# A change to a kernel

A Trainium2 kernel in raw Bass. Each change is traced through the code before it is run; then its result is given, and at the end why.

## The inputs

From the reference program:

~~~python
D_MODEL = 1024
BATCH = 1
SEQ = 256
DEPTH = 2
DEC_BATCH = 8
DEC_SEQ = 1
PAST_LEN = 2048
PAGE_SIZE = 128
D_CONV = D_MODEL // 2
CONV_W = 3
RET_HEADS = 4
RET_DK = 128
RET_DV = 128
D_RET = RET_HEADS * RET_DK
RET_CHUNK = 128
ROPE_BASE = 10000.0
D_FF = 3584
N_EXPERTS = 8
TOP_K = 2
D_EXPERT = 3584
D_PLE = 256
EPS = 1e-6
N_IN = 3 * D_CONV + 4 * D_RET + 2 * D_MODEL
N_DENSE = (DEPTH + 1) // 2
N_MOE = DEPTH // 2
kernel_name = "hybrid_conv_retention_moe_decoder_step"
_drawn_inputs = setup_inputs
def setup_inputs(seed: int = 0) -> dict:
    key = jax.random.key(seed)
    ks = jax.random.split(key, 32)
    f32 = jnp.float32
    nrm = lambda k, shape, scale: jax.random.normal(k, shape, f32) * scale
    gain = lambda k, shape: 1.0 + 0.02 * jax.random.normal(k, shape, f32)
    return {
        "x_prompt": nrm(ks[0], (BATCH, SEQ, D_MODEL), 1.0),
        "x_sample": nrm(ks[1], (DEC_BATCH, DEC_SEQ, D_MODEL), 1.0),
        "state_conv": nrm(ks[2], (DEPTH, DEC_BATCH, CONV_W - 1, D_CONV), 1.0),
        "state_ret": nrm(ks[3], (DEPTH, DEC_BATCH, RET_HEADS, RET_DK, RET_DV), 0.1),
        "p_prompt": nrm(ks[4], (DEPTH, BATCH, SEQ, D_PLE), 1.0),
        "p_sample": nrm(ks[5], (DEPTH, DEC_BATCH, DEC_SEQ, D_PLE), 1.0),
        "norm_mix_g": gain(ks[6], (DEPTH, D_MODEL)),
        "w_in": nrm(ks[7], (DEPTH, D_MODEL, N_IN), D_MODEL ** -0.5),
        "conv_w": nrm(ks[8], (DEPTH, CONV_W, D_CONV), CONV_W ** -0.5),
        "w_conv_out": nrm(ks[9], (DEPTH, D_CONV, D_MODEL), D_CONV ** -0.5),
        "w_ret_out": nrm(ks[10], (DEPTH, RET_HEADS * RET_DV, D_MODEL), (RET_HEADS * RET_DV) ** -0.5),
        "w_o": nrm(ks[11], (DEPTH, D_MODEL, D_MODEL), D_MODEL ** -0.5),
        "norm_ffn_g": gain(ks[12], (DEPTH, D_MODEL)),
        "w_dense_gu": nrm(ks[13], (N_DENSE, D_MODEL, 2 * D_FF), D_MODEL ** -0.5),
        "w_dense_down": nrm(ks[14], (N_DENSE, D_FF, D_MODEL), D_FF ** -0.5),
        "w_router": nrm(ks[15], (N_MOE, D_MODEL, N_EXPERTS), D_MODEL ** -0.5),
        "w_exp_gu": nrm(ks[16], (N_MOE, N_EXPERTS, D_MODEL, 2 * D_EXPERT), D_MODEL ** -0.5),
        "w_exp_down": nrm(ks[17], (N_MOE, N_EXPERTS, D_EXPERT, D_MODEL), D_EXPERT ** -0.5),
        "norm_ple_g": gain(ks[18], (DEPTH, D_MODEL)),
        "w_ple": nrm(ks[19], (DEPTH, D_PLE, D_MODEL), D_PLE ** -0.5),
        "w_ple_gate": nrm(ks[20], (DEPTH, D_MODEL, D_MODEL), D_MODEL ** -0.5),
        "norm_final_g": gain(ks[21], (D_MODEL,)),
    }
def setup_inputs(seed=0):
    import zlib
    import numpy as np
    out = dict(_drawn_inputs(seed))
    spreads = {}
    factors = {'norm_ple_g': 5.186, 'norm_final_g': 2.73}
    for name, (base, spread) in spreads.items():
        noise = np.random.default_rng([zlib.crc32(name.encode()), seed]).standard_normal(out[name].shape)
        drawn = base * np.exp(spread * noise) if base else spread * noise
        out[name] = __import__('jax').numpy.asarray(drawn.astype(out[name].dtype))
    for name, factor in factors.items():
        out[name] = (out[name] * factor).astype(out[name].dtype)
    return out
~~~

## The kernel

This version passes the check below. Parts that the changes do not touch are left out, as marked.

~~~python
import numpy as np
import concourse.bass as bass
from concourse import mybir
from contextlib import ExitStack
D = 1024
SEQ = 256
NB = 8
T = SEQ + NB
KT = D // 128
DC = 512
NH = 4
DK = 128
# ... lines 13 to 15 left out
DEPTH = 2
# ... lines 17 to 25 left out
C_ID, C_ONE, C_CENT = 0, 128, 256
C_COS, C_SIN = 384, 384 + T
C_DEC = C_SIN + T
C_KD = C_DEC + NH * SEQ
C_EYE24 = C_KD + NH * 2
C_M1, C_M2 = C_EYE24 + 8, C_EYE24 + 9
# ... lines 32 to 35 left out
NCONST = C_SLOT + 1
NSMALL = 80 + DEPTH * 64 + 64
GAMMA = [1.0 - 2.0 ** (-5.0 - h) for h in range(NH)]
def constants():
# ... lines 40 to 46 left out
    ang = (pos[None, :] * inv[:, None]).astype(np.float32).astype(np.float64)
    c[:half, C_COS:C_COS + T] = np.cos(ang)
    c[half:, C_COS:C_COS + T] = np.cos(ang)
    c[:half, C_SIN:C_SIN + T] = np.sin(ang)
    c[half:, C_SIN:C_SIN + T] = -np.sin(ang)
    m = np.arange(128)[:, None]
    l = np.arange(SEQ)[None, :]
    s = DK ** -0.5
    for h in range(NH):
        lg = float(np.log(np.float32(GAMMA[h])))
        d = np.where(l >= m, np.exp(np.maximum(l - m, 0) * lg), 0.0) * s
# ... lines 58 to 66 stand in the diff
    c[:, C_SLOT] = 3 * TT + 1 + np.arange(128)
    c[:TT, C_ROW:C_ROW + 3] = t[:, None] + TT * np.arange(3)[None, :] + 1
    return c
def chunk_bases():
    b, at = [], 0
    for l in range(DEPTH):
# ... lines 73 to 99 left out
GAIN = {0: 0, 3: 8, 1: 16, 4: 24, 2: 32, 5: 40, 6: 48}
CONVW = 56
def program(nc, A, O):
# ... lines 103 to 106 left out
    with es:
        def sb(name, shape, dt=F32):
            return es.enter_context(nc.sbuf_tensor(name, shape, dt))
        def sem(name):
            return es.enter_context(nc.semaphore(name))
# ... lines 112 to 117 left out
        con = sb("con", [128, NCONST])
# ... lines 119 to 129 left out
        sq = sb("sq", [128, T])
        sacc = sb("sacc", [128, T])
        FR = 28 * T
        fr_at = nc.sbuf_usable_end - FR * 4
        fr_at -= fr_at % 32
        fr = nc.alloc_sbuf_tensor_at("fr", [128, FR], F32R, offset=fr_at)
        scr = nc.alloc_sbuf_tensor_at("scr", [128, 20 * T], F32, offset=fr_at + 8 * T * 4)
# ... lines 137 to 141 left out
        PS = es.enter_context(nc.psum_tensor("PS", [128, 8, 512], F32))
        ident = con[:, C_ID:C_ID + 128]
        ones = con[:, C_ONE:C_ONE + 128]
        centre = con[:, C_CENT:C_CENT + 128]
        cos = con[:, C_COS:C_COS + T]
# ... lines 147 to 154 stand in the diff
        row1 = con[0:TT, C_ROW:C_ROW + 3]
        slot1 = con[:, C_SLOT:C_SLOT + 1]
        zt = z[:, :].rearrange("p (t c) -> p t c", c=T)
        frt = fr[:, :].rearrange("p (t c) -> p t c", c=T)
# ... lines 159 to 166 left out
        praw = scr[:, 0:4 * T].rearrange("p (k t) -> p k t", k=4)
        CBt, CCt, CHt = zt[:, 0:4, :], zt[:, 4:8, :], zt[:, 8:12, :]
        Qt, Kt, Vt, Gt = zt[:, 12:16, :], zt[:, 16:20, :], zt[:, 20:24, :], zt[:, 24:28, :]
# ... lines 170 to 180 stand in the diff
        diag = scr[0:TT, 1056:2112].rearrange("p (n c) -> p n c", c=TT)
        frs = sb("frs", [128, 3, 3])
        FIN_AT = (0, 128, T - 128)
# ... lines 184 to 202 left out
        hsum = scr[0:TT, 960:960 + 3 * D].rearrange("p (t f) -> p t f", t=3)
# ... lines 204 to 209 left out
        sel = ph[0:TT, 0:2, :].rearrange("p a t -> p (a t)")[:, 0:384].rearrange("p (i s) -> p i s", i=3)
        selT = pl[:, 0, :]
        sgm, aam = z[:, z_skip:z_skip + 512], z[:, z_skip + 512:z_skip + 1024]
# ... lines 213 to 219 stand in the diff
        srs = sb("srs", [128, 1])
        passes = sb("passes", [1, 2], I32)
        gidx = sb("gidx", [128, 1], U32)
# ... lines 223 to 227 left out
        in_con, in_id, in_x = sem("in_con"), sem("in_id"), sem("in_x")
        in_small, in_p, p_lo = sem("in_small"), sem("in_p"), sem("p_lo")
        tile_ready, tile_taken = sem("tile_ready"), sem("tile_taken")
        idr_done, pad_done = sem("idr_done"), sem("pad_done")
# ... lines 232 to 239 left out
        rope_ready, bank3_ready, vT_ready, ktok_ready, vtok_ready = (
            sem("rope_ready"), sem("bank3_ready"), sem("vT_ready"), sem("ktok_ready"), sem("vtok_ready"))
        score_ready, sc_ready, so_ready, so_sent = (
            sem("score_ready"), sem("sc_ready"), sem("so_ready"), sem("so_sent"))
        kv_outer, s_new = sem("kv_outer"), sem("s_new")
        s_in = [sem("s_in0"), sem("s_in1")]
        s_sent = [sem("s_sent0"), sem("s_sent1")]
        o_ready, o_taken, os_taken, cent_ready, oc_ready, osq_ready, og_ready = (
            sem("o_ready"), sem("o_taken"), sem("os_taken"), sem("cent_ready"), sem("oc_ready"),
# ... lines 249 to 279 left out
        kv_zero = sem("kv_zero")
# ... lines 281 to 291 left out
        scrt = scr[:, :].rearrange("p (t c) -> p t c", c=T)
        def sq_tile(norm, j):
            return (pgt if norm in (0, 5) else scrt)[:, j, :]
        def xg_tile(j):
# ... lines 296 to 302 stand in the diff
            if norm in (3, 6):
                return x_ready, 8 * (norm // 3 - 1) + j + 1
            if norm == 0:
                return (in_x if j < 4 else in_x2), 16
            base = {1: TB[0]["o"], 2: TB[0]["down1"], 4: TB[1]["o"]}[norm]
            return tile_taken, base + j + 1
# ... lines 309 to 312 left out
        IN_BANK.update({TB[l]["o"] + i: 4 + i for l in range(DEPTH) for i in range(2)})
# ... lines 314 to 361 left out
        def _(sp):
# ... lines 363 to 370 left out
            for l in range(DEPTH):
                b = CB[l]
                win = rows(A["w_in"][l], 8)
                if l == 0:
                    for i in range(14):
                        if 2 <= i < RAW:
                            sp.wait_ge((raw_half2, raw_landed[0], raw_landed[1], raw_landed[3])[i - 2], 16)
                        if i == 2:
                            sp.dma_start(con[:, 0:256], A["constants"][:, 0:256]).then_inc(in_id, 16)
                        if i == 4:
                            sp.dma_start(con[:, 256:], A["constants"][:, 256:]).then_inc(in_con, 16)
# ... lines 382 to 447 left out
        def _(pool):
# ... lines 449 to 485 left out
            for l in range(DEPTH):
# ... lines 487 to 489 left out
                    pool.wait_ge(so_sent, 16 * l)
                def load_state(h):
# ... lines 492 to 498 stand in the diff
                pool.wait_ge(tile_taken, t["in"] + 12)
                if l > 0:
                    pool.wait_ge(y_conv, l)
                    pool.wait_ge(cbt_ready, l)
                pool.tensor_tensor(ub[:, :, 2:2 + SEQ], CCt[:, :, 0:SEQ], CHt[:, :, 0:SEQ], ALU.mult).then_inc(u_ready, 1)
                pool.tensor_tensor(us[:, :, :], CCt[:, :, SEQ:T], CHt[:, :, SEQ:T], ALU.mult).then_inc(u_ready, 1)
# ... lines 505 to 509 left out
                pool.tensor_copy(cbt[:, :, 0:2], ub[:, :, SEQ:SEQ + 2]).then_inc(pad_done, 1)
                pool.tensor_copy(new[:, :, :, 0], old[:, :, :, 1]).then_inc(pad_done, 1)
                pool.tensor_copy(new[:, :, :, 1], us[:, :, :]).then_inc(pad_done, 1)
                pool.wait_ge(pad_done, 1 + 3 * (l + 1))
                pool.nop().then_inc(cbt_ready, 1)
# ... lines 515 to 523 stand in the diff
                for h in range(NH):
                    r = 4 * l + h
                    pool.wait_ge(s_new, 2 * r + 2)
                    pool.dma_start(O["state_tiles"][l, h], St[r % 2]).then_inc(s_sent[r % 2], 16)
                    if h + 2 < NH:
# ... lines 529 to 532 left out
                pool.tensor_tensor(rtmp, Qt, Qt, ALU.mult).then_inc(osq_ready, 1)
                pool.wait_ge(gsilu_ready, l + 1)
                pool.tensor_tensor(Qt, Qt, Gt, ALU.mult).then_inc(og_ready, 1)
                pool.wait_ge(a_gated, 8 * (l + 1))
                for j in range(KT):
                    pool.wait_ge(tile_taken, t["ret"] + j + 1)
# ... lines 539 to 543 left out
            pool.memset(sq[:, :], 0.0).then_inc(zero_done, 1)
            pool.wait_ge(zero_done, 1)
            for c in range(4):
                pool.dma_start(yrow.rearrange("(p a) f -> p a f", p=98)[:, :, 256 * c:256 * c + 256],
                               sq[0:98, 0:256].unsqueeze(1).to_broadcast([98, 4, 256])).then_inc(yrow_out, 16)
# ... lines 549 to 582 left out
            pool.wait_ge(cout_sent, 16 * DEPTH)
            pool.wait_ge(so_sent, 16 * DEPTH)
            for i in range(2):
                pool.wait_ge(s_sent[i], 16 * 2 * DEPTH)
        def dense_act(act, cast, root, split_x):
            b, t = CB[0], TB[0]
            def pair(q, c, tile, turns=0):
                gb = ffn_tiles(q)[0]
                cast(c + AHEAD, turns)
                act.wait_ge(tile_taken, tile + 2 + 12 * turns)
                nc.scalar.activation(gb, gb, ACT.Silu).then_inc(f_silu, 1)
                cast(c + 1 + AHEAD, turns)
            def hi(q, pos, turns=0):
                act.wait_ge(f_act, 1 + q + 3 * turns)
                dst = frt[:, ds(turns * 6 + 2 * pos, 2), :]
                nc.scalar.activation(dst, ffn_tiles(q)[2], ACT.Copy).then_inc(f_hi, 1)
            for hf in range(2):
                c0 = b["ffn"] + 22 * hf
                t0 = t[f"gu{hf}"]
                if hf == 0:
                    cast(c0 + AHEAD)
                    root(1)
                    act.wait_ge(tile_taken, t0 + 2)
# ... lines 606 to 619 left out
        def ple_act(act, cast, root, split_x, square, l, turns=0):
# ... lines 621 to 626 left out
            def final_tile(j):
                act.wait_ge(*x_at(6, j))
                nc.scalar.activation(xg_tile(j), x[:, j, :], ACT.Copy,
                                     scale=vec[:, GAIN[6] + j:GAIN[6] + j + 1]).then_inc(xg_done, 1)
# ... lines 631 to 664 left out
        def moe_act(act, cast, root, split_x, square, take_pw):
# ... lines 666 to 680 left out
            nc.scalar.activation(rt[:, 0:3], PS[0:TT, 7, 24:27], ACT.Abs_reciprocal_sqrt, bias=epsb[0:TT, :],
                                 scale=1.0 / D).then_inc(route_act, 1)
# ... lines 683 to 711 left out
            def row_outputs(it):
                act.wait_ge(y_ready, it + 1)
                after(act, ys_sent, it * 16)
                for i in range(2):
                    nc.scalar.activation(ys[:, 512 * i:512 * i + 512], PS[:, i, :], ACT.Copy,
                                         scale=sgate[:, 0:1]).then_inc(ys_done, 1)
# ... lines 718 to 766 left out
            for i in range(2):
                act.wait_ge(*((y_ready, last + 1) if i else (y_left, 1)))
                nc.scalar.activation(yh[:, 512 * i:512 * i + 512], PS[:, i, :], ACT.Copy,
                                     scale=sgate[:, 0:1]).then_inc(yh_done, 1)
# ... lines 771 to 783 left out
        def _(act):
            def cast(c, turns=0):
# ... lines 786 to 788 left out
                nc.scalar.activation(whi[:, c % CAST, :], raw[:, c % RAW, :], ACT.Copy).then_inc(hi_done, 1)
            def split_x(norm, tiles=range(KT)):
                for j in tiles:
                    act.wait_ge(*x_at(norm, j))
                    nc.scalar.activation((ph2t if norm == 2 else xht)[:, j, :], x[:, j, :], ACT.Copy,
                                         scale=vec[:, GAIN[norm] + j:GAIN[norm] + j + 1]).then_inc(xh_ready, 1)
# ... lines 795 to 797 left out
            def root(norm):
# ... lines 799 to 802 left out
                nc.scalar.activation(sq_root[:, :], PS[:, 3, 0:T], ACT.Abs_reciprocal_sqrt, bias=epsb[:, :],
                                     scale=1.0 / D).then_inc(root_ready, 1)
            act.dma_start(small[:, :], A["small_tiles"]).then_inc(in_small, 16)
            act.wait_ge(eps_done, 1)
            nc.scalar.activation(sgate[:, :], epsb[:, :], ACT.Copy).then_inc(xh_ready, 1)
# ... lines 808 to 810 left out
            for c, landed in enumerate((raw_half, raw_half2)):
                act.wait_ge(landed, 16)
                nc.scalar.activation(whi[:, c, 0:1024], raw[:, c, 0:1024], ACT.Copy).then_inc(half_hi, 1)
            split_x(0, range(4, 8))
            for c in range(2):
                act.wait_ge(raw_landed[c], 16)
                nc.scalar.activation(whi[:, c, 1024:CH], raw[:, c, 1024:CH], ACT.Copy).then_inc(hi_done, 1)
# ... lines 818 to 820 left out
            nc.scalar.activation(idr[:, :], ident, ACT.Copy).then_inc(idr_done, 1)
            for l in range(DEPTH):
                b, t = CB[l], TB[l]
                mixn = NORM_OF["in", l]
                if l == 0:
                    cast(b["in"] + AHEAD)
# ... lines 827 to 843 stand in the diff
                    for n in (2 * s - 4, 2 * s - 3):
                        act.wait_ge(tile_taken, t["gate"] + n + 1)
# ... lines 846 to 868 stand in the diff
                    if s == 7:
                        act.wait_ge(var_ready, l + 1)
# ... lines 871 to 876 stand in the diff
                        for j in range(4 * s, 4 * s + 4):
                            p = t["conv"] + j
                            act.wait_ge(tile_ready, p + 1)
                            nc.scalar.activation(zt[:, j, :], PS[:, p % RING, 0:T], ACT.Copy).then_inc(tile_taken, 1)
# ... lines 881 to 884 left out
                    if s == 8:
                        act.wait_ge(r32, l + 1)
                        nc.scalar.activation(fr[:, 0:4 * T], Qt, ACT.Copy).then_inc(r_hi, 1)
# ... lines 888 to 891 left out
                def m_round(j):
                    act.wait_ge(m32, 8 * l + j + 1)
                    nc.scalar.activation(frt[:, 8 + j, :], zt[:, j, :], ACT.Copy).then_inc(m_hi, 1)
                def take_pw(j):
                    p = t["pw"] + j
                    act.wait_ge(tile_ready, p + 1)
                    nc.scalar.activation(zt[:, 20 + j, :], PS[:, pw_bank(p), 0:T], ACT.Copy).then_inc(tile_taken, 1)
# ... lines 899 to 902 left out
                for i in range(4):
                    cast(b["o"] + i + AHEAD)
                    if l == 1 and i == 0:
                        act.wait_ge(vtok_ready, 16)
                        nc.scalar.activation(wrh[:, :], wrr[:, :], ACT.Copy).then_inc(wr_hi, 1)
                    split_x(NORM_OF["ffn", l], range(max(2 * i - 1, 0), 2 * i + 1))
                split_x(NORM_OF["ffn", l], (7,))
                if l == 0:
                    dense_act(act, cast, root, split_x)
                    act.wait_ge(tile_taken, t["pw"])
# ... lines 913 to 922 left out
            nc.scalar.activation(frs[:, 0, :], PS[:, 1, 0:3], ACT.Abs_reciprocal_sqrt, bias=epsb[:, :],
                                 scale=1.0 / D).then_inc(root_ready, 1)
            act.wait_ge(frs_ready, 1)
            for i in range(3):
                act.wait_ge(finT_ready, 1)
                nc.scalar.activation(xtok[:, i, 0:512], PS[:, FIN_BANK[i][0], :], ACT.Copy,
                                     scale=frs[:, 1, i:i + 1]).then_inc(out_left, 1)
            act.wait_ge(out_left, 3)
            act.wait_ge(out_right, 3)
            act.dma_start(O["y_sample"][:, 0, :], xtok[128 - NB:128, 2, :]).then_inc(out_sent, 16)
        def dense_dve(dve, v, cast, recip, take, split_x):
# ... lines 934 to 948 left out
            def product(q, p, turns=0):
                gb, ub_, ab = ffn_tiles(q)
                dve.wait_ge(f_silu, q + 1 + 3 * turns)
                dve.wait_ge(tile_taken, p + 4 + 12 * turns)
                v.tensor_tensor(ab, gb, ub_, ALU.mult).then_inc(f_act, 1)
            def rest(q, pos, turns=0):
# ... lines 955 to 957 left out
                v.tensor_tensor(frt[:, ds(turns * 6 + 14 + 2 * pos, 2), :], ab,
                                frt[:, ds(turns * 6 + 2 * pos, 2), :].bitcast(F32), ALU.subtract).then_inc(f_lo, 1)
            for hf in range(2):
# ... lines 961 to 967 left out
                for i in range(8):
# ... lines 969 to 973 left out
                    v.tensor_tensor(x[:, i, :], PS[:, p % RING, 0:T], x[:, i, :], ALU.add).then_inc(tile_taken, 1)
# ... lines 975 to 1241 left out
        def _(dve):
# ... lines 1243 to 1252 left out
            def split_x(n8, norm, j):
# ... lines 1254 to 1258 left out
                v.scalar_tensor_tensor(lo[:, j, :], x[:, j, :], vec[:, GAIN[norm] + j:GAIN[norm] + j + 1],
                                       hi[:, j, :].bitcast(F32), ALU.mult, ALU.subtract).then_inc(xl_ready, 1)
# ... lines 1261 to 1274 left out
            def take(p, dst, in1, op=ALU.mult, turns12=0):
                dve.wait_ge(tile_ready, p + 1 + turns12)
                v.tensor_tensor(dst, PS[:, in_bank(p), 0:T], in1, op).then_inc(tile_taken, 1)
            v.memset(sq[:, :], 0.0).then_inc(warm_ready, 1)
            v.memset(epsb[:, :], EPS).then_inc(eps_done, 1)
            dve.nop().then_inc(tile_taken, 1)
# ... lines 1281 to 1286 left out
            def rest_half(c, hf):
# ... lines 1288 to 1292 left out
                v.tensor_tensor(wlo[:, c, cols], raw[:, c, cols], whi[:, c, cols].bitcast(F32),
                                ALU.subtract).then_inc(half_lo if hf == 0 else lo_done, 1)
# ... lines 1295 to 1307 left out
            for l in range(DEPTH):
                b, t = CB[l], TB[l]
                mixn = NORM_OF["in", l]
                def w_in(i):
# ... lines 1312 to 1319 left out
                    if l == 0 and i == 5:
                        dve.wait_ge(p_hi, 1)
                        v.tensor_tensor(pl[:, :, :], praw, ph[:, :, :].bitcast(F32), ALU.subtract).then_inc(p_lo, 1)
                def rope(X, half, n):
# ... lines 1324 to 1329 left out
                    else:
                        link(v.tensor_tensor(X, X, cos.unsqueeze(1).to_broadcast([128, 4, T]), ALU.mult))
                        v.tensor_tensor(X, X, rtmp, ALU.add).then_inc(rope_ready, 1)
                        dve.wait_ge(rope_ready, n)
                old = cst[:, l, :, :].rearrange("p k (b w) -> p k b w", w=2)
                def conv(tap):
                    for j in range(4):
                        w = vec[:, CONVW + 12 * l + 4 * tap + j:CONVW + 12 * l + 4 * tap + j + 1]
                        yp, ys = CCt[:, j, 0:SEQ], CCt[:, j, SEQ:T]
                        if tap == 2:
                            v.tensor_scalar(yp, ub[:, j, 2:2 + SEQ], w, None, ALU.mult).then_inc(dve_chain, 1)
                            ins = v.tensor_scalar(ys, us[:, j, :], w, None, ALU.mult)
                        else:
                            v.scalar_tensor_tensor(yp, ub[:, j, tap:tap + SEQ], w, yp, ALU.mult, ALU.add).then_inc(dve_chain, 1)
# ... lines 1344 to 1347 left out
                for i in range(13):
# ... lines 1349 to 1354 left out
                            dve.nop().then_inc(y_conv, 1)
                    elif i in (9, 10):
                        if l == 0 and i == 9:
# ... lines 1358 to 1365 stand in the diff
                take(t["in"] + 27, zt[:, 27, :], rstd[:, :])
                cast(b["in"] + 13 + AHEAD)
                def gated(s):
# ... lines 1369 to 1371 left out
                for s in range(SLOTS):
                    if 1 <= s < NH + 1:
                        r = 4 * l + s - 1
                        def state(hf):
                            dve.wait_ge(kv_outer, 2 * r + hf + 1)
                            S = St[r % 2][:, 512 * hf:512 * hf + 512]
                            v.scalar_tensor_tensor(S, S, float(np.float32(GAMMA[s - 1])), PS[:, 7, :],
# ... lines 1379 to 1403 stand in the diff
                        newton(gstat[:, 1, :], gstat[:, 0, :], gstat[:, 1, :])
                        v.tensor_tensor(diag, ident[0:TT, 0:TT].unsqueeze(1).to_broadcast([TT, 12, TT]),
                                        gstat[:, 1, :].unsqueeze(2).to_broadcast([TT, 12, TT]), ALU.mult).then_inc(diag_ready, 1)
                    if s == 8:
                        dve.wait_ge(rsb_ready, l + 1)
                        dve.wait_ge(og_ready, l + 1)
                        v.tensor_tensor(Qt, Qt, PS[:, 4:8, 0:T], ALU.mult).then_inc(r32, 1)
# ... lines 1411 to 1415 left out
                    if s == 9:
                        dve.wait_ge(r32, l + 1)
                        dve.wait_ge(r_hi, l + 1)
                        v.tensor_tensor(fr[:, 4 * T:8 * T].rearrange("p (k t) -> p k t", k=4), Qt,
                                        frt[:, 0:4, :].bitcast(F32), ALU.subtract).then_inc(r_lo, 1)
                    if s == 2:
                        dve.wait_ge(tile_taken, t["gate"])
# ... lines 1423 to 1425 left out
                def m_rest(j):
                    dve.wait_ge(m_hi, 8 * l + j + 1)
                    v.tensor_tensor(frt[:, 16 + j, :], zt[:, j, :], frt[:, 8 + j, :].bitcast(F32),
                                    ALU.subtract).then_inc(m_lo, 1)
                dve.wait_ge(a_gated, 8 * (l + 1))
                for i in range(2):
                    for j in range(4 * i, 4 * i + 4):
# ... lines 1433 to 1438 left out
                        v.tensor_tensor(rg_, PS[:, p % RING, 0:T], rg_, ALU.mult).then_inc(tile_taken, 1)
# ... lines 1440 to 1444 left out
                for i in range(4):
                    cast(b["o"] + i + AHEAD)
                    if l == 1 and i == 0:
                        dve.wait_ge(wr_hi, 1)
                        v.tensor_tensor(wrl[:, :], wrr[:, :], wrh[:, :].bitcast(F32), ALU.subtract).then_inc(wr_lo, 1)
                    if i > 0:
                        split_x(8 * (1 + 3 * l), fn, 2 * i - 1)
                    for j in (2 * i, 2 * i + 1):
                        p = t["o"] + j
                        dve.wait_ge(tile_ready, p + 1)
                        v.tensor_tensor(x[:, j, :], PS[:, in_bank(p), 0:T], x[:, j, :], ALU.add).then_inc(tile_taken, 1)
                        dve.wait_ge(tile_taken, p + 1)
                    split_x(8 * (1 + 3 * l), fn, 2 * i)
                split_x(8 * (1 + 3 * l), fn, 7)
                if l == 0:
# ... lines 1460 to 1462 left out
                    dve.wait_ge(tile_taken, t["pg"])
# ... lines 1464 to 1485 left out
        def moe_pe(pe, ready, three, tiles_hi, tile_lo, stat):
            mm = nc.tensor.matmul
            b = CB[1]["ffn"]
            PWC = CB[1]["pw"]
            def pw_tile(j):
                if j == 0:
                    ready(PWC)
                pe.wait_ge(tile_taken, PW1 - 2 + j if j < 2 else PW1 + j - 1)
# ... lines 1494 to 1758 left out
        def _(pe):
            mm = nc.tensor.matmul
# ... lines 1761 to 1846 left out
            def first_in():
# ... lines 1848 to 1884 left out
                mm(PS[:, 3, 0:T], ones, nwt[:, :], start=False, stop=True).then_inc(stat_ready, 1)
            def in_chunk(i):
                p = TB[0]["in"] + 2 * i
                ready(i)
                for n in range(2):
                    if i in (3, 4) and 2 * i + n < 9:
                        pe.wait_ge(tile_taken, TB[0]["in"] + 2 * i + n - 5)
                    elif i > 2:
                        pe.wait_ge(tile_taken, p + n - RING + 1)
# ... lines 1894 to 1899 left out
            def stat(norm):
# ... lines 1901 to 1903 left out
                mm(PS[:, 3, 0:T], ones, sacc[:, :], start=True, stop=True).then_inc(stat_ready, 1)
# ... lines 1905 to 1908 left out
            for l in range(DEPTH):
# ... lines 1910 to 1916 left out
                    for i in range(2, 14):
                        chunk(b["in"] + i, t["in"] + 2 * i, 8, 2, xht, xlt)
# ... lines 1919 to 1938 stand in the diff
                            mm(PS[:, 5, 384:512], ktok[:, 128 * i:128 * i + 128], vtok[:, 128 * i:128 * i + 128],
                               start=i == 0, stop=i == 1)
                        pe.wait_ge(sc_ready, 2 * r + 2)
                        mm(PS[:, 5, 0:256], vtok[:, 0:128], sc[:, 0:256], start=True, stop=False, skip_group_check=True)
                        mm(PS[:, 5, 128:256], vtok[:, 128:256], sc[:, 256:384], start=False, stop=True,
# ... lines 1944 to 1969 stand in the diff
                        for h in range(NH):
                            ins = mm(PS[:, 4 + h, 0:T], centre, Qt[:, h, :], start=True, stop=True)
                        ins.then_inc(cent_ready, 1)
                    if s == 7:
                        pe.wait_ge(osq_ready, l + 1)
                        for h in range(NH):
                            for i in range(3):
                                ins = mm(PS[0:TT, 3, 3 * h + i:3 * h + i + 1], rtmp[:, h, TT * i:TT * i + TT],
                                         ones[:, 0:1], start=True, stop=True)
# ... lines 1979 to 2015 left out
            def final(k):
                if k in (0, 4):
                    pe.wait_ge(tile_taken, TB[1]["pg"] + (6 if k else 5))
# ... lines 2019 to 2028 left out
            pe.wait_ge(tile_taken, TB[1]["pg"] + 7)
# ... lines 2030 to 2035 left out
_OUTS = [("y_prompt", (1, SEQ, D)), ("y_sample", (NB, 1, D)), ("conv_tiles", (DEPTH, 128, 4, 18)),
         ("ret_tiles", (DEPTH, 128, NH, DK)), ("state_tiles", (DEPTH, NH, 128, NB * DK))]
def tiles_of(rows):
    return np.ascontiguousarray(np.swapaxes(rows, -1, -2).reshape(*rows.shape[:-2], -1, 128, rows.shape[-2]))
def laid_out(inputs):
    given = {name: np.ascontiguousarray(inputs[name]) for name in _WEIGHTS}
    xs = np.concatenate([inputs["x_prompt"][0], inputs["x_sample"][:, 0]])
    given["x_tiles"] = np.ascontiguousarray(tiles_of(xs).transpose(1, 0, 2))
    ps = np.concatenate([inputs["p_prompt"][:, 0], inputs["p_sample"][:, :, 0]], axis=1)
    given["p_tiles"] = np.ascontiguousarray(tiles_of(ps).reshape(4, 128, T).transpose(1, 0, 2))
    gains = [inputs["norm_mix_g"], inputs["norm_ffn_g"], inputs["norm_ple_g"], inputs["norm_final_g"], inputs["conv_w"]]
    vecs = np.concatenate([np.asarray(g).reshape(-1, 128) for g in gains])
# ... lines 2048 to 2054 stand in the diff
def kernel(**inputs):
    import concourse.bacc as bacc
    from concourse.bass_utils import run_bass_kernel_spmd
    nc = bacc.Bacc("TRN2", target_bir_lowering=False, num_devices=1)
    arrays, A, O = {}, {}, {}
    for name, a in laid_out(inputs).items():
# ... lines 2061 to 2065 left out
    r = run_bass_kernel_spmd(nc, [arrays], core_ids=[0])
    out = {name: r.results[0][f"out_{name}"] for name, _ in _OUTS}
    conv = out["conv_tiles"].reshape(DEPTH, 128, 4, 18)
# ... lines 2069 to 2074 stand in the diff
~~~

## The check

Each version is built for the chip and then run in the instruction-level simulator with its race detector on. The run must end, and the outputs must be finite and agree with the reference within bounds. A version can fail by a data race, a semaphore race, a deadlock, NaN or inf, wrong values, a read of memory that it has not written, or a refusal by the build. The simulator fills memory that was never written with NaN and refuses most reads of bytes that still belong to an earlier tile.

## Change 1, to the kernel above

~~~diff
--- before.py
+++ after.py
@@ -58,9 +58,8 @@
         c[:, C_DEC + h * SEQ:C_DEC + (h + 1) * SEQ] = d
         for i in range(2):
             c[:, C_KD + 2 * h + i] = np.exp((SEQ - 1 - 128 * i - m[:, 0]) * lg) * s
-    c[:24, C_EYE24:C_EYE24 + 8] = np.tile(np.eye(8), (3, 1))
-    c[8:16, C_M1] = 1.0
-    c[16:24, C_M2] = s
+    c[:40, C_EYE24:C_EYE24 + 8] = np.tile(np.eye(8), (5, 1))
+    c[24:40, C_M1] = 1.0
     c[:, C_IOTA:C_IOTA + 128] = np.arange(128)[None, :]
     t = np.arange(TT)
     c[:TT, C_TRI:C_TRI + TT] = (t[:, None] < t[None, :])
@@ -147,8 +146,8 @@
         sin = con[:, C_SIN:C_SIN + T]
         dec = con[:, C_DEC:C_DEC + NH * SEQ].rearrange("p (h l) -> p h l", h=NH)
         kd = con[:, C_KD:C_KD + 8]
-        eye24 = con[0:24, C_EYE24:C_EYE24 + 8]
-        m1, m2 = con[0:24, C_M1:C_M1 + 1], con[0:24, C_M2:C_M2 + 1]
+        eye40 = con[0:40, C_EYE24:C_EYE24 + 8]
+        q_mask = con[:, C_M1:C_M1 + 1]
         iota = con[0:TT, C_IOTA:C_IOTA + 128]
         iota8 = con[0:TT, C_IOTA:C_IOTA + 8]
         tri = con[0:TT, C_TRI:C_TRI + TT]
@@ -170,11 +169,12 @@
         rtmp = scr[:, 0:4 * T].rearrange("p (h t) -> p h t", h=4)
         ktok, vtok = scr[:, 0:256], scr[:, 256:512]
         sc = scr[:, 512:896]
-        vd = fr[0:24, 8 * T + 896:8 * T + 1920].rearrange("p (b e) -> p b e", b=8)
-        kraw = scr[0:24, 896:1024]
-        kst = fr[0:24, 8 * T + 1920:8 * T + 2048]
-        kst128 = fr[:, 8 * T + 1920:8 * T + 2048]
-        vd128 = fr[:, 8 * T + 896:8 * T + 1920].rearrange("p (b e) -> p b e", b=8)
+        kqd = fr[0:40, 8 * T + 896:8 * T + 1920].rearrange("p (b e) -> p b e", b=8)
+        kqd128 = fr[:, 8 * T + 896:8 * T + 1920].rearrange("p (b e) -> p b e", b=8)
+        vst = fr[0:24, 8 * T + 1920:8 * T + 2048]
+        vst128 = fr[:, 8 * T + 1920:8 * T + 2048]
+        kq_rows = sq[:, 0:160].rearrange("p (h c b) -> p h c b", h=NH, c=5)
+        v_rows = sq[:, 160:256].rearrange("p (h c b) -> p h c b", h=NH, c=3)
         kv128 = fr[:, 8 * T + 896:8 * T + 2048]
         St = [scr[:, 2112 + 1024 * i:3136 + 1024 * i] for i in range(2)]
         so = scr[:, 4160:4672].rearrange("p (h e) -> p h e", h=4)
@@ -213,7 +213,7 @@
         rt = z[0:TT, 1600:2200]
         wr2 = sb("wr2", [128, 128], F32R)
         wrh, wrl = wr2[:, 0:64], wr2[:, 64:128]
-        vst = wr2[0:24, :]
+        q_ones = wr2[:, :]
         lgT = z[0:NE, 2400:2400 + T]
         posm = sb("posm", [TT, 3, ITEMS + 1])
         rg = sb("rg", [TT, 3, 2 + ITEMS])
@@ -296,7 +296,7 @@
             return scrt[:, 8 + j, :]
         ms_ready = sem("ms_ready")
         y_left, k_rows = sem("y_left"), sem("k_rows")
-        kst_ready, vst_ready, kv_rows, kraw_ready = sem("kst_ready"), sem("vst_ready"), sem("kv_rows"), sem("kraw_ready")
+        vst_ready, row_hi, qb_ready, os_mult = sem("vst_ready"), sem("row_hi"), sem("qb_ready"), sem("os_mult")
         def x_at(norm, j):
             if norm == 5:
                 return moe_done, j + 1
@@ -492,7 +492,7 @@
                     r = 4 * l + h
                     if r >= 2:
                         pool.wait_ge(s_sent[r % 2], 16 * (r // 2))
-                        pool.wait_ge(bank3_ready, 6 * l + h + 1 if h >= 2 else 6 * l - 6 + h + 5)
+                        pool.wait_ge(os_mult, 2 * r - 2)
                     pool.dma_start(St[r % 2], A["state_tiles"][l, h]).then_inc(s_in[r % 2], 16)
                 load_state(0)
                 load_state(1)
@@ -515,9 +515,6 @@
                 pool.dma_start(O["conv_tiles"][l], cbt[:, :, :]).then_inc(cout_sent, 16)
                 pool.wait_ge(y_conv, l + 1)
                 pool.tensor_tensor(CHt, CBt, CCt, ALU.mult).then_inc(a32, 1)
-                pool.wait_ge(tile_taken, t["in"] + 24)
-                pool.tensor_copy(sq[:, 96:192].rearrange("p (h c b) -> p h c b", h=NH, c=3),
-                                 Vt[:, :, SEQ:T].unsqueeze(2).to_broadcast([128, NH, 3, NB])).then_inc(kv_rows, 1)
                 pool.wait_ge(p_lo, 1)
                 pool.wait_ge(rope_ready, 2 * l + 2)
                 pool.memset(kv128.bitcast(F32), 0.0).then_inc(kv_zero, 1)
@@ -827,17 +824,29 @@
                     cast(b["in"] + 1 + AHEAD)
                 root(mixn)
                 for i in range(1, 14):
+                    if i == 13:
+                        act.wait_ge(rope_ready, 2 * l + 1)
+                        act.wait_ge(tile_taken, t["in"] + 24)
+                        nc.scalar.activation(kq_rows[:, :, 3:5, :].bitcast(F32R),
+                                             Qt[:, :, SEQ:T].unsqueeze(2).to_broadcast([128, NH, 2, NB]),
+                                             ACT.Copy).then_inc(row_hi, 1)
+                        nc.scalar.activation(v_rows[:, :, 0:2, :].bitcast(F32R),
+                                             Vt[:, :, SEQ:T].unsqueeze(2).to_broadcast([128, NH, 2, NB]),
+                                             ACT.Copy, scale=float(DK ** -0.5)).then_inc(row_hi, 1)
                     if l > 0 or i > 1:
                         cast(b["in"] + i + AHEAD)
+                    if l == 0 and i == 6:
+                        act.wait_ge(in_con, 16)
+                        nc.scalar.activation(q_ones, ones, ACT.Copy, scale=q_mask).then_inc(idr_done, 1)
                     if l == 0 and i == 5:
                         act.wait_ge(in_p, 16)
                         nc.scalar.activation(ph[:, :, :], praw, ACT.Copy).then_inc(p_hi, 1)
                 act.wait_ge(a32, l + 1)
                 nc.scalar.activation(fr[:, 0:4 * T], CHt, ACT.Copy).then_inc(a_hi, 1)
                 act.wait_ge(rope_ready, 2 * l + 2)
-                nc.scalar.activation(sq[:, 0:96].rearrange("p (h c b) -> p h c b", h=NH, c=3),
+                nc.scalar.activation(kq_rows[:, :, 0:3, :].bitcast(F32R),
                                      Kt[:, :, SEQ:T].unsqueeze(2).to_broadcast([128, NH, 3, NB]),
-                                     ACT.Copy).then_inc(k_rows, 1)
+                                     ACT.Copy).then_inc(row_hi, 1)
                 if l > 0:
                     act.wait_ge(so_sent, 16 * l)
                 def sigmoids(s):
@@ -846,23 +855,20 @@
                         g = gate_tile(n)
                         nc.scalar.activation(g, g, ACT.Sigmoid).then_inc(gsig, 1)
                 for s in range(SLOTS):
-                    if s < NH:
-                        h = s
-                        act.wait_ge(bank3_ready, 6 * l + s + 1)
-                        for i in range(2):
-                            nc.scalar.activation(ktok[:, 128 * i:128 * i + 128], PS[:, 3, 128 * i:128 * i + 128], ACT.Copy,
-                                                 scale=kd[:, 2 * h + i:2 * h + i + 1]).then_inc(ktok_ready, 1)
-                        if s == 0:
-                            act.wait_ge(kv_zero, l + 1)
-                        nc.scalar.activation(kst, PS[0:24, 3, 256:384], ACT.Copy, scale=m1).then_inc(ktok_ready, 1)
-                        nc.scalar.activation(kraw, PS[0:24, 3, 256:384], ACT.Copy).then_inc(kraw_ready, 1)
-                    if 2 <= s < NH + 2:
-                        act.wait_ge(bank3_ready, 6 * l + s + 1)
-                        nc.scalar.activation(Qt[:, s - 2, SEQ:T], PS[:, 3, 384:384 + NB], ACT.Copy).then_inc(os_taken, 1)
                     if 1 <= s < NH + 1:
                         act.wait_ge(o_ready, 4 * l + s)
                         nc.scalar.activation(so[:, s - 1, :], PS[:, 5, 384:512], ACT.Copy).then_inc(so_ready, 1)
                         nc.scalar.activation(Qt[:, s - 1, 0:SEQ], PS[:, 5, 0:SEQ], ACT.Copy).then_inc(o_taken, 1)
+                    if s < NH:
+                        h = s
+                        act.wait_ge(bank3_ready, 4 * l + s + 1)
+                        for i in range(2):
+                            nc.scalar.activation(ktok[:, 128 * i:128 * i + 128], PS[:, 3, 128 * i:128 * i + 128], ACT.Copy,
+                                                 scale=kd[:, 2 * h + i:2 * h + i + 1]).then_inc(ktok_ready, 1)
+                        act.wait_ge(vtok_ready, 8 * l + 2 * s + 1)
+                        if s == 0:
+                            act.wait_ge(kv_zero, l + 1)
+                        nc.scalar.activation(vst, PS[0:24, 6, 256:384], ACT.Copy).then_inc(vst_ready, 1)
                     if s == 6:
                         act.wait_ge(cent_ready, l + 1)
                         nc.scalar.activation(Qt, PS[:, 4:8, 0:T], ACT.Copy).then_inc(oc_ready, 1)
@@ -871,6 +877,13 @@
                         nc.scalar.activation(gstat[:, 1, :], PS[0:TT, 3, 0:12], ACT.Abs_reciprocal_sqrt, bias=epsb[0:TT, :],
                                              scale=1.0 / DK).then_inc(groot_ready, 1)
                     cast(slot_chunk(b, s) + AHEAD)
+                    if 1 <= s < NH + 1:
+                        act.wait_ge(os_mult, 8 * l + 2 * s)
+                        for i in range(NB):
+                            part = PS[:, 7 if i < 4 else 5, 128 * (i % 4):128 * (i % 4) + 128]
+                            ins = nc.scalar.activation(part, part, ACT.Copy,
+                                                       accum_out=Qt[:, s - 1, SEQ + i:SEQ + i + 1])
+                        ins.then_inc(os_taken, 1)
                     if s == 0:
                         act.wait_ge(tile_taken, t["conv"])
                     if s < 2:
@@ -1358,8 +1371,17 @@
                             dve.wait_ge(in_con, 16)
                         rope(Qt, i - 9, 2 * l + 1)
                     elif i in (11, 12):
+                        if i == 12:
+                            dve.wait_ge(row_hi, 3 * l + 2)
+                            v.tensor_tensor(kq_rows[:, :, 4, :].bitcast(F32R), Qt[:, :, SEQ:T], kq_rows[:, :, 3, :],
+                                            ALU.subtract).then_inc(k_rows, 1)
+                            v.scalar_tensor_tensor(v_rows[:, :, 2, :].bitcast(F32R), Vt[:, :, SEQ:T], float(DK ** -0.5),
+                                                   v_rows[:, :, 0, :], ALU.mult, ALU.subtract).then_inc(k_rows, 1)
                         rope(Kt, i - 11, 2 * l + 2)
                 take(t["in"] + 26, zt[:, 26, :], rstd[:, :])
+                dve.wait_ge(row_hi, 3 * l + 3)
+                v.tensor_tensor(kq_rows[:, :, 1, :].bitcast(F32R), Kt[:, :, SEQ:T], kq_rows[:, :, 0, :],
+                                ALU.subtract).then_inc(k_rows, 1)
                 dve.wait_ge(a_hi, l + 1)
                 v.tensor_tensor(fr[:, 4 * T:8 * T].rearrange("p (k t) -> p k t", k=4), CHt,
                                 frt[:, 0:4, :].bitcast(F32), ALU.subtract).then_inc(a_lo, 1)
@@ -1379,25 +1401,25 @@
                                                    ALU.mult, ALU.add).then_inc(s_new, 1)
                         dve.wait_ge(s_in[r % 2], 16 * (r // 2 + 1))
                         state(0)
+                        state(1)
                     if s < NH:
                         dve.wait_ge(vT_ready, 4 * l + s + 1)
                         v.tensor_copy(vtok, PS[:, 6, 0:256]).then_inc(vtok_ready, 1)
-                        v.tensor_scalar(vst, PS[0:24, 6, 256:384], m2, None, ALU.mult).then_inc(vst_ready, 1)
-                        dve.wait_ge(ktok_ready, 12 * l + 3 * s + 3)
-                        dve.wait_ge(kraw_ready, 4 * l + s + 1)
-                        v.tensor_tensor(kst, kraw, kst.bitcast(F32), ALU.subtract).then_inc(kst_ready, 1)
-                        dve.wait_ge(vst_ready, 8 * l + 2 * s + 1)
-                        v.scalar_tensor_tensor(vst, PS[0:24, 6, 256:384], float(DK ** -0.5), vst.bitcast(F32),
-                                               ALU.mult, ALU.subtract).then_inc(vst_ready, 1)
-                        dve.wait_ge(vst_ready, 8 * l + 2 * s + 2)
-                        dve.wait_ge(kst_ready, 4 * l + s + 1)
-                        v.tensor_tensor(vd, vst.bitcast(F32).unsqueeze(1).to_broadcast([24, 8, 128]),
-                                        eye24.unsqueeze(2).to_broadcast([24, 8, 128]), ALU.mult).then_inc(vtok_ready, 1)
                         dve.wait_ge(score_ready, 4 * l + s + 1)
                         v.tensor_tensor(sc[:, 0:256], PS[:, 4, 0:256], dec[:, s, :], ALU.mult).then_inc(sc_ready, 1)
                         v.tensor_tensor(sc[:, 256:384], PS[:, 4, 256:384], dec[:, s, 0:128], ALU.mult).then_inc(sc_ready, 1)
                     if 1 <= s < NH + 1:
-                        state(1)
+                        dve.wait_ge(s_new, 2 * r + 2)
+                        for hf, bank in enumerate((7, 5)):
+                            dve.wait_ge(qb_ready, 2 * r + hf + 1)
+                            v.tensor_tensor(PS[:, bank, :], PS[:, bank, :], St[r % 2][:, 512 * hf:512 * hf + 512],
+                                            ALU.mult).then_inc(os_mult, 1)
+                    if s < NH:
+                        if s == 0:
+                            dve.wait_ge(kv_zero, l + 1)
+                        dve.wait_ge(ktok_ready, 8 * l + 2 * s + 2)
+                        v.tensor_tensor(kqd, PS[0:40, 3, 256:384].unsqueeze(1).to_broadcast([40, 8, 128]),
+                                        eye40.unsqueeze(2).to_broadcast([40, 8, 128]), ALU.mult).then_inc(vtok_ready, 1)
                     if s == 7:
                         dve.wait_ge(groot_ready, l + 1)
                         link(v.tensor_scalar(gstat[:, 0, :], PS[0:TT, 3, 0:12], 1.0 / DK, EPS, ALU.mult, ALU.add))
@@ -1919,20 +1941,21 @@
                 pe.wait_ge(ms_ready, turn_of(NORM_OF["in", l]) + 1)
                 pe.wait_ge(p_lo, 1)
                 pe.wait_ge(rope_ready, 2 * l + 2)
-                pe.wait_ge(kv_rows, l + 1)
-                pe.wait_ge(k_rows, l + 1)
+                pe.wait_ge(k_rows, 3 * l + 3)
+                pe.wait_ge(idr_done, 2)
                 pe.wait_ge(tile_taken, t["in"] + 24)
                 for s in range(SLOTS):
                     if s > 0 and s <= NH:
                         h, r = s - 1, 4 * l + s - 1
-                        pe.wait_ge(ktok_ready, 3 * r + 3)
-                        pe.wait_ge(kst_ready, r + 1)
+                        pe.wait_ge(ktok_ready, 2 * r + 2)
+                        pe.wait_ge(vst_ready, r + 1)
                         pe.wait_ge(vtok_ready, 2 * r + 2)
                         if r > 0:
                             pe.wait_ge(s_new, 2 * r)
                             pe.wait_ge(o_taken, r)
+                            pe.wait_ge(os_taken, r)
                         def outer(hf):
-                            mm(PS[:, 7, :].rearrange("p (b e) -> p b e", b=4), kst128, vd128[:, 4 * hf:4 * hf + 4, :],
+                            mm(PS[:, 7, :].rearrange("p (b e) -> p b e", b=4), vst128, kqd128[:, 4 * hf:4 * hf + 4, :],
                                start=True, stop=True).then_inc(kv_outer, 1)
                         outer(0)
                         for i in range(2):
@@ -1944,26 +1967,22 @@
                            skip_group_check=True).then_inc(o_ready, 1)
                         pe.wait_ge(s_new, 2 * r + 1)
                         outer(1)
-                    if s < NH + 2:
-                        if s > 2:
-                            pe.wait_ge(os_taken, 4 * l + s - 2)
-                        if s < NH:
-                            for i in range(2):
-                                nc.tensor.transpose(PS[:, 3, 128 * i:128 * i + 128], Kt[:, s, 128 * i:128 * i + 128], ident)
-                            ins = nc.tensor.transpose(PS[0:24, 3, 256:384], sq[:, 24 * s:24 * s + 24], ident)
-                        if s >= 2:
-                            r = 4 * l + s - 2
-                            pe.wait_ge(s_new, 2 * r + 2)
-                            for i in range(NB):
-                                ins = mm(PS[:, 3, 384 + i:385 + i], St[r % 2][:, 128 * i:128 * i + 128],
-                                         Qt[:, s - 2, SEQ + i:SEQ + i + 1], start=True, stop=True)
-                        ins.then_inc(bank3_ready, 1)
+                    if s < NH:
+                        for i in range(2):
+                            nc.tensor.transpose(PS[:, 3, 128 * i:128 * i + 128], Kt[:, s, 128 * i:128 * i + 128], ident)
+                        nc.tensor.transpose(PS[0:40, 3, 256:384], sq[:, 40 * s:40 * s + 40], ident).then_inc(bank3_ready, 1)
                     if s < NH:
                         for i in range(2):
                             nc.tensor.transpose(PS[:, 6, 128 * i:128 * i + 128], Vt[:, s, 128 * i:128 * i + 128], ident)
-                        nc.tensor.transpose(PS[0:24, 6, 256:384], sq[:, 96 + 24 * s:120 + 24 * s], ident).then_inc(vT_ready, 1)
+                        nc.tensor.transpose(PS[0:24, 6, 256:384], sq[:, 160 + 24 * s:184 + 24 * s], ident).then_inc(vT_ready, 1)
                         mm(PS[:, 4, 0:256], Kt[:, s, 0:128], Qt[:, s, 0:256], start=True, stop=True)
                         mm(PS[:, 4, 256:384], Kt[:, s, 128:256], Qt[:, s, 128:256], start=True, stop=True).then_inc(score_ready, 1)
+                    if s > 0 and s <= NH:
+                        pe.wait_ge(s_new, 2 * r + 2)
+                        pe.wait_ge(o_taken, r + 1)
+                        for hf, bank in enumerate((7, 5)):
+                            mm(PS[:, bank, :].rearrange("p (b e) -> p b e", b=4), q_ones, kqd128[:, 4 * hf:4 * hf + 4, :],
+                               start=True, stop=True).then_inc(qb_ready, 1)
                     if s == 6:
                         pe.wait_ge(os_taken, 4 * l + 4)
                         pe.wait_ge(o_taken, 4 * l + 4)
@@ -2048,7 +2067,7 @@
     convs = tiles_of(np.asarray(inputs["state_conv"]).reshape(DEPTH, 2 * NB, DC)).transpose(2, 0, 1, 3).reshape(128, -1)
     router = np.asarray(inputs["w_router"])[0].reshape(KT, 128, NE).transpose(1, 0, 2).reshape(128, -1)
     given["small_tiles"] = np.ascontiguousarray(np.concatenate([vecs.T, convs, router], axis=1))
-    state = np.asarray(inputs["state_ret"]).transpose(0, 2, 3, 1, 4)
+    state = np.asarray(inputs["state_ret"]).transpose(0, 2, 4, 1, 3)
     given["state_tiles"] = np.ascontiguousarray(state.reshape(DEPTH, NH, DK, NB * DK))
     given["constants"] = constants()
     return given
@@ -2069,6 +2088,6 @@
     conv_prompt = conv[..., 0:2].transpose(0, 3, 2, 1).reshape(DEPTH, 1, CW - 1, DC)
     conv_sample = conv[..., 2:].reshape(DEPTH, 128, 4, NB, 2).transpose(0, 3, 4, 2, 1).reshape(DEPTH, NB, CW - 1, DC)
     ret_prompt = out["ret_tiles"].reshape(DEPTH, DK, NH, DK).transpose(0, 2, 1, 3).reshape(DEPTH, 1, NH, DK, DK)
-    ret_sample = out["state_tiles"].reshape(DEPTH, NH, DK, NB, DK).transpose(0, 3, 1, 2, 4)
+    ret_sample = out["state_tiles"].reshape(DEPTH, NH, DK, NB, DK).transpose(0, 3, 1, 4, 2)
     return tuple(np.ascontiguousarray(a) for a in (out["y_prompt"], out["y_sample"], conv_prompt, ret_prompt,
                                                    conv_sample, ret_sample))
~~~

### Trace

1. Hunks in order.
   - Constants: `C_EYE24` becomes five stacked eyes on rows 0-39; `C_M1` is 1 on rows 24-39; `C_M2` is no longer filled.
   - Views: `eye40`, `q_mask`; `kqd`/`kqd128` (scr columns 896:1920), `vst`/`vst128` (1920:2048); `kq_rows` = sq 0:160, `v_rows` = sq 160:256; `q_ones` = all of `wr2`.
   - Semaphores: `row_hi`, `qb_ready`, `os_mult` are new; `kst_ready`, `kv_rows`, `kraw_ready` go.
   - Pool: `load_state` waits `os_mult`; the V row copy goes.
   - ACT: hi rows, `q_ones`, slot reorder, accumulating reads of banks 7 and 5.
   - DVE: lo rows, both states early, in-place PSUM products, `kqd` last.
   - PE: new waits, a 40-row transpose, two `q_ones` matmuls; the 8 small matmuls go.
   - Host: state transposed in and out.

2. Algebra. Column 40s+8c+b of sq becomes row 8c+b. Rows 0-23 of `kqd` hold k_hi, k_lo, k_hi; rows 24-39 hold q_hi, q_lo. `vst` rows are v_hi, v_hi, v_lo, scaled by DK**-0.5. The outer product is therefore v_hi k_hi + v_hi k_lo + v_lo k_hi, laid out as (dv; b, dk). Do the q rows leak into it? `vst128` rows 24-127 are zero from `pool.memset(kv128.bitcast(F32), 0.0)`. In the other direction, `q_ones` is 1 only on rows 24-39, so each output partition gets q_hi+q_lo of sample b. Multiplying by the state and summing over dk gives the reading. The values agree.

3. Host. (L,B,H,DK,DV) under `transpose(0, 2, 4, 1, 3)` is (L,H,DV,B,DK), matching the device layout. The output `transpose(0, 3, 1, 4, 2)` gives (L,B,H,DK,DV). Correct.

4. sq rows. Widths: 4·5·8 = 160, 4·3·8 = 96, sum 256 of 264. ACT at i=13 waits `rope_ready` 2l+1 and `tile_taken` in+24, then gives `row_hi` two increments. DVE at i=12 waits 3l+2, overwrites c=4 and v c=2, then ropes K. After that rope ACT writes c=0..2 (third `row_hi`), and DVE after take 26 waits 3l+3 and overwrites c=1. PE waits `k_rows` 3l+3, covering all three DVE writes, each after its ACT write. Every part that is read has been written.

5. Can ACT at i=13 and DVE at i=12 wait for each other? ACT needs the Q rope, which DVE gives at i=10, and tile 23, taken around i=11. ACT has issued the casts for i up to 12 by then, so chunks 11 and 12 do not need anything behind that wait. The body of `w_in` is left out; the printed order shows no cycle. DVE's later wait for 3l+3 needs `a32`, which needs `y_conv` from a DVE step before i=9. It closes.

6. `q_ones`. ACT waits `in_con` at i=6, after copying `ident`, whose DMA also brings `ones`. The `in_id` wait itself is in left-out lines before that copy. The second `idr_done` increment comes from the same engine as the first; PE waits 2. Later `wrh` overwrites `wr2` behind `act.wait_ge(vtok_ready, 16)`. That count is reached at layer 1 head 3's `kqd` write, before PE's last `q_ones` read. Is this a race? ACT at l=1, s=4 has already waited `os_mult` 8+8 = 16, and each `os_mult` follows its `qb_ready`. The last matmul has finished before ACT reaches the router copy. `wrl` is DVE's own write after the same `qb_ready` wait.

7. Slot 0. PE writes banks 3, 6 and 4. ACT reads bank 3 into `ktok` (count 2). DVE reads bank 6 into `vtok` (count 1), then ACT waits `vtok_ready` 1 before reading bank 6 into `vst`: no two readers meet in one bank. DVE's `kqd` waits `ktok_ready` 2 before reading bank 3. Both writers wait `kv_zero`. `PS[0:40, 3, 256:384]` starts at partition 0 and is the only PSUM input.

8. Slot 1, r=0. PE waits `ktok_ready` 2, `vst_ready` 1, `vtok_ready` 2; outer(0) fills bank 7; bank 5 gets the outputs; after `s_new` 1, outer(1). DVE's `state(0)` then `state(1)` need `kv_outer` 1 and 2; the `sc_ready` on PE's path came from DVE's previous slot, so moving `state(1)` up makes no cycle. PE transposes head 1, then waits `s_new` 2 and `o_taken` 1 and writes q to 7 and 5. ACT's bank 5 reads now stand at its slot's head, before anything waiting on PE's later transposes. DVE multiplies at `qb_ready` 1 and 2; ACT sums at `os_mult` 2.

9. Reuse over slots. ACT's next `vst` write follows `bank3_ready` s+1, behind outer(1) in PE order; the Trainium skill's TensorE page says matmuls complete in program order. DVE's next `kqd` write follows both `qb_ready` waits. ACT's next `ktok` follows `o_ready` of the previous head. PE's next bank 7 and bank 5 writes wait `os_taken` r, emitted after all eight ACT reads. At r=7 the waits are `ktok_ready` 16, `vst_ready` 8, `vtok_ready` 16, `s_new` 14, `o_taken` 7, `os_taken` 7, all matching two, one, two, two, one and one per head.

10. New operands. `v.tensor_tensor(PS[:, bank, :], PS[:, bank, :], St..., ALU.mult)` has one PSUM and one SBUF input and fp32 output, legal under the Trainium skill's PSUM page. ACT's in-place fp32 copy to PSUM is also legal; `accum_out` writes a [128,1] fp32 column, and the ScalarE tables page gives ACTIVATE a free-dimension sum. Only the last of eight increments `os_taken`; the PSUM page calls the ScalarE queue strict FIFO.

11. State buffers. `load_state` for r waits 2r−2, the count after head r−2's two products: r=2 gives 2, r=4 gives 6, r=7 gives 12. Heads share St by parity, so the reader is finished. The store is covered by `s_sent`.

12. Later aliases. `diag` (1056:2112) and `rtmp` overlap `kqd`; DVE has passed the last `qb_ready` by s=7, and Pool's product is part of the chain after s=6. At s=6 PE waits `os_taken` 4l+4 before banks 4-7. `bank3_ready` now has four per layer and ACT's wait uses 4l+s+1.

13. Does Pool lose an order by dropping its `tile_taken` wait? The following `rope_ready` 2l+2 comes from DVE after the V tiles, so the memset is no earlier than before.

14. Weighing. No fault follows from the printed lines. The riskiest new access is `q_ones` in `wr2`, closed by `act.wait_ge(os_mult, 8 * l + 2 * s)`; next are the accumulated reads of banks 7 and 5, closed by `pe.wait_ge(os_taken, r)`. What remains uncertain is the left-out casts and the accumulator's handling by the builder. The forecast is a pass.

Verdict before the run: it passes the check (chance of passing: 81 in 100).

### Result

The version passed the check. It also gave the right result on a Trainium2 chip.

## Why change 1 passed

A near version failed with a data race:

~~~text
PsumBankConflict: PSUM bank conflict (core 0): Activation READ(PS) and the earlier DVE READ(PS) both use PSUM bank 6, partitions 0-31, and nothing orders them: the earlier instruction is DVE instruction #103 and engine Activation is only synchronized with DVE instructions through #99.
Prior Instruction I-3215 : DVE TensorCopy wait:S[vT_ready]>=1 out=[dt.float32@scr_50_set+256:[[5280, 128], [1, 256]]] in=[dt.float32@PS_set+3072:[[4096, 128], [1, 256]]]  update:S[vtok_ready]++1
[cut]
~~~

From that version to this one:

~~~diff
--- before.py
+++ after.py
@@ -866,5 +866,5 @@
                             nc.scalar.activation(ktok[:, 128 * i:128 * i + 128], PS[:, 3, 128 * i:128 * i + 128], ACT.Copy,
                                                  scale=kd[:, 2 * h + i:2 * h + i + 1]).then_inc(ktok_ready, 1)
-                        act.wait_ge(vT_ready, 4 * l + s + 1)
+                        act.wait_ge(vtok_ready, 8 * l + 2 * s + 1)
                         if s == 0:
                             act.wait_ge(kv_zero, l + 1)
@@ -1418,5 +1418,5 @@
                         if s == 0:
                             dve.wait_ge(kv_zero, l + 1)
-                        dve.wait_ge(bank3_ready, 4 * l + s + 1)
+                        dve.wait_ge(ktok_ready, 8 * l + 2 * s + 2)
                         v.tensor_tensor(kqd, PS[0:40, 3, 256:384].unsqueeze(1).to_broadcast([40, 8, 128]),
                                         eye40.unsqueeze(2).to_broadcast([40, 8, 128]), ALU.mult).then_inc(vtok_ready, 1)
~~~

The place most easily broken is the new split of one PSUM bank between two readers. PE fills bank 6 with the V transposes; DVE runs `v.tensor_copy(vtok, PS[:, 6, 0:256])` and ACT runs `nc.scalar.activation(vst, PS[0:24, 6, 256:384], ACT.Copy)`. The columns are disjoint, but the Trainium skill's PSUM page says two engines in one bank and quadrant collide, reads against reads included. That rule, which the message also applies, decides the case.

Here ACT waits `act.wait_ge(vtok_ready, 8 * l + 2 * s + 1)`. The first increment of each head comes from the DVE copy, so at l=0, s=0 the value 1 means that copy is done. The near version waited on `vT_ready`, which only shows that PE had finished. Its message names the DVE TensorCopy into scr+256, I-3215, with ACT synchronized only through DVE #99. The ACT instruction is cut, and is likely the `vst` copy, the printed ACT read of bank 6 in that slot.

The sibling is bank 3: ACT reads `ktok` and DVE reads for `kqd`. `dve.wait_ge(ktok_ready, 8 * l + 2 * s + 2)` orders them; the near version waited on `bank3_ready`. The printed part of the message does not name that pair, and no run shown changes that wait alone.

The trace in hindsight. The forecast was right. Step 7 decided it: `vtok_ready` 1 orders the two readers of bank 6, and `ktok_ready` 2 those of bank 3. Recounting gives the same values at r=7: 16, 8, 16, 14, 7 and 7. Step 5 rested on the left-out body of `w_in`, and step 6 on the left-out `in_id` wait. The pass settles both for the simulator, along with step 14's doubts about casts and the accumulator. The chip result was also right, separately from the simulator.

To carry over. When a change gives a second engine a read of a PSUM bank, check that it waits on the first reader's completion and not only on the PE write, even where the columns are disjoint.
